# A change to a kernel

A Trainium2 kernel in raw Bass. Each change is traced through the code before it is run; then its result is given, and at the end why.

## The inputs

From the reference program:

~~~python
D_MODEL = 1024
BATCH = 1
SEQ = 512
DEPTH = 1
DEC_BATCH = 8
DEC_SEQ = 8
PAST_LEN = 512
PAGE_SIZE = 128
D_MIX = D_MODEL
C_POOL = D_MIX // 2
POOL_WINDOWS = (2, 4, 8, 16)
POOL_GC = C_POOL // len(POOL_WINDOWS)
POOL_HIST = max(POOL_WINDOWS) - 1
D_ATT = D_MIX - C_POOL
HEAD_DIM = 64
N_HEADS = D_ATT // HEAD_DIM
IDX_HEADS = 8
IDX_DIM = 64
TOPK_MAX = 256
N_BUCKETS = 32
MAX_DISTANCE = 128
D_FF = 4 * D_MODEL
Q_BLOCK = 128
EPS = 1e-6
OFF_Q = C_POOL
OFF_K = OFF_Q + D_ATT
OFF_V = OFF_K + D_ATT
OFF_QI = OFF_V + D_ATT
OFF_KI = OFF_QI + IDX_HEADS * IDX_DIM
OFF_WI = OFF_KI + IDX_DIM
D_IN = OFF_WI + IDX_HEADS
kernel_name = "hybrid_pool_dsa_decoder_step"
_drawn_inputs = setup_inputs
def setup_inputs(seed: int = 0) -> dict:
    key = jax.random.key(seed)
    ks = jax.random.split(key, 24)
    f32 = jnp.float32
    n_pages = PAST_LEN // PAGE_SIZE
    n_phys = (DEC_BATCH * n_pages * 5) // 4
    nrm = lambda k, shape, s: jax.random.normal(k, shape, f32) * s
    page_table = jax.random.permutation(ks[0], n_phys)[:DEC_BATCH * n_pages]
    page_table = page_table.reshape(DEC_BATCH, n_pages).astype(jnp.int32)
    return {
        "x_prompt": nrm(ks[1], (BATCH, SEQ, D_MODEL), 1.0),
        "x_sample": nrm(ks[2], (DEC_BATCH, DEC_SEQ, D_MODEL), 1.0),
        "cache_k": nrm(ks[3], (DEPTH, n_phys, PAGE_SIZE, N_HEADS, HEAD_DIM), 1.0),
        "cache_v": nrm(ks[4], (DEPTH, n_phys, PAGE_SIZE, N_HEADS, HEAD_DIM), 1.0),
        "cache_kidx": nrm(ks[5], (DEPTH, n_phys, PAGE_SIZE, IDX_DIM), 1.0),
        "state_pool": nrm(ks[6], (DEPTH, DEC_BATCH, POOL_HIST, C_POOL), 1.0),
        "page_table": page_table,
        "c_prompt": nrm(ks[7], (BATCH, D_MODEL), 1.0),
        "c_sample": nrm(ks[8], (DEC_BATCH, D_MODEL), 1.0),
        "rel_bias": nrm(ks[9], (N_BUCKETS, N_HEADS), 0.5),
        "ada_w": nrm(ks[10], (DEPTH, D_MODEL, 6 * D_MODEL), 0.3 * D_MODEL ** -0.5),
        "ada_b": nrm(ks[11], (DEPTH, 6 * D_MODEL), 0.02),
        "ln1_pre": 1.0 + nrm(ks[12], (DEPTH, D_MODEL), 0.05),
        "ln1_post": 1.0 + nrm(ks[13], (DEPTH, D_MODEL), 0.05),
        "ln2_pre": 1.0 + nrm(ks[14], (DEPTH, D_MODEL), 0.05),
        "ln2_post": 1.0 + nrm(ks[15], (DEPTH, D_MODEL), 0.05),
        "w_in": nrm(ks[16], (DEPTH, D_MODEL, D_IN), D_MODEL ** -0.5),
        "pool_w": nrm(ks[17], (DEPTH, len(POOL_WINDOWS), POOL_GC, POOL_GC), POOL_GC ** -0.5),
        "pool_scale": 1.0 + nrm(ks[18], (DEPTH, C_POOL), 0.1),
        "w_out": nrm(ks[19], (DEPTH, D_MIX, D_MODEL), D_MIX ** -0.5),
        "w_ff1": nrm(ks[20], (DEPTH, D_MODEL, D_FF), D_MODEL ** -0.5),
        "w_ff2": nrm(ks[21], (DEPTH, D_FF, D_MODEL), D_FF ** -0.5),
    }
def setup_inputs(seed=0):
    import zlib
    import numpy as np
    out = dict(_drawn_inputs(seed))
    spreads = {}
    factors = {'ln1_post': 3.843, 'ln2_pre': 3.854, 'ln2_post': 4.048}
    for name, (base, spread) in spreads.items():
        noise = np.random.default_rng([zlib.crc32(name.encode()), seed]).standard_normal(out[name].shape)
        drawn = base * np.exp(spread * noise) if base else spread * noise
        out[name] = __import__('jax').numpy.asarray(drawn.astype(out[name].dtype))
    for name, factor in factors.items():
        out[name] = (out[name] * factor).astype(out[name].dtype)
    return out
~~~

## The kernel

This version passes the check below. Parts that the changes do not touch are left out, as marked.

~~~python
from contextlib import ExitStack
import numpy as np
import concourse.bass as bass
from concourse import mybir
F32 = mybir.dt.float32
F32R = mybir.dt.float32r
I32 = mybir.dt.int32
ALU = mybir.AluOpType
ACT = mybir.ActivationFunctionType
AX_X = mybir.AxisListType.X
D = 1024
KC = D // 128
TP = 512
NT = TP // 128
DB, DS = 8, 8
TS = DB * DS
PAST, PAGE = 512, 128
NPG = PAST // PAGE
H, HD = 8, 64
# ... lines 20 to 48 left out
def constants():
# ... lines 50 to 70 left out
    sel_t = np.zeros((128, 9)); sel_p = np.zeros((128, 128)); sel_s = np.zeros((128, 64))
# ... lines 72 to 91 left out
    for b in range(DB):
# ... lines 93 to 101 left out
def plan_pieces():
    p = [("ada", i) for i in range(8)]
    p += [("qi", 0), ("qi", 1), ("kiwi", 0), ("k", 0), ("k", 1), ("q", 0), ("u", 0)]
    p += [("u", 1), ("q", 1), ("v", 0), ("v", 1), ("poolw", 0)]
    p += [("ada", i) for i in FILL]
# ... lines 107 to 111 left out
AT = {key: n for n, key in enumerate(PIECES)}
SPLIT = [n for n, key in enumerate(PIECES) if key[0] != "ada"]
NTH = {n: x for x, n in enumerate(SPLIT)}
ADA_NTH = {key[1]: x for x, key in enumerate(key for key in PIECES if key[0] == "ada")}
COL0 = {"qi": OFF_QI, "k": OFF_K, "q": OFF_Q, "u": 0}
ADA_ROW = {i: (i if i < 8 else i - 12 if 12 <= i < 20 else i - 8 if i < 12 else i - 16) for i in range(24)}
def piece_shape(kind):
    if kind in ("ada", "v", "wo", "w2"):
        return 4, 512
    return {"kiwi": (KC, 136), "poolw": (NG, 128)}.get(kind, (KC, 256))
def plan_norms():
# ... lines 123 to 128 left out
        if j:
            squares.append((2, LATE[j - 1]))
            roots.append((2, LATE[j - 1]))
    squares += [(3, t, 0) for t in range(NT + 1)] + [(3, t, 1) for t in LATE]
# ... lines 133 to 138 stand in the diff
        count[bank] += 1
        use[key] = (bank, count[bank])
    take("cT", 3)
    take("rowsT", 4)
    for i in range(1, 8, 2):
        take(("ada", i), i // 2 % 2)
    take(("modT", 0), 3)
    for kc in range(KC):
        take(("hT", 0, kc), 4 + kc % 4)
    take(("hTS", 0), 3)
    for i in range(2):
        take(("qi", 2 * i), 0), take(("qi", 2 * i + 1), 1), take(("qiR", i), 2), take(("qiS", i), 2)
    take("ki", 0), take("kw", 1), take("kiR", 2), take("kiS", 3), take("kiwi", 4)
    take("wiT", 4), take("wiR", 5)
    take("biasrow", 6)
    for t in range(1, NT):
        for h in range(H):
            take(("ix", t, h), (3 if h // 2 % 2 == 0 else 6) + h % 2)
    for j in range(4):
        take(("toep", j), 6 + j % 2)
    take("toepS", 6)
    for bp in range(4):
        take(("kxT", bp), 5)
        take(("ixS", bp), 6), take(("ixSn", bp), 7)
        if bp == 0:
            take("scS", 3), take("scSn", 4)
    take("hist", 5)
    for kind, i in (("k", 0), ("k", 1), ("q", 0), ("u", 0), ("u", 1), ("q", 1)):
        take((kind, 2 * i), 0), take((kind, 2 * i + 1), 1), take((kind + "R", i), 2), take((kind + "S", i), 2)
    for g in range(NG):
        take(("uo", g), 3 + g % 2)
    for t in range(NT + 1):
        take(("kout", t), 5 + t % 2)
    for t in range(NT + 1):
        take(("v", t), 3 + t)
    for g in range(NG):
        take(("pm", g), g % 2), take(("pmS", g), 2)
    for n in range(NT * H + 4):
        if n < NT * H:
            take(("lg", n), 3 + n % 2)
        if n >= 5 and n % 2 == 1:
            take(("pv", (n - 5) // 2), 6 + n // 2 % 2)
        if 2 <= n <= NT * H + 1:
# ... lines 182 to 189 stand in the diff
    for bp in range(4):
        take(("lgS", bp), 3), take(("lgSn", bp), 4)
        take(("pTS", bp), 5), take(("pTSn", bp), 6)
        take(("pvR", bp), 7), take(("pvS", bp), 6)
    for j in range(2):
        take(("gP", 0, j), j), take(("gS", 0, j), 2 + 5 * j)
    for nh in range(2):
        for t in range(NT + 1):
            take(("wo", nh, t), 3 + t)
    for kc in range(KC):
        if kc == 0:
            take(("hTS", 1), 7)
        take(("hT", 1, kc), 3 + kc % 3)
    for j in range(2):
        take(("gP", 1, j), 3 + 2 * j), take(("gS", 1, j), 4 + 2 * j)
    for f in range(QF):
        for i in range(4):
            for u in range(4):
                take(("w1", 8 * f + 2 * i + u // 2, u % 2), (4 * i + u) % 3)
        for nh in range(2):
            for t in range(NT + 1):
                take(("w2", f, nh, t), 3 + t)
# ... lines 212 to 215 left out
def last_use(kind, i):
# ... lines 217 to 220 left out
    return {"ada": ("ada", i), "kiwi": "kiR", "v": ("v", NT), "poolw": ("pmS", NG - 1)}.get(kind) or {
        "wo": ("wo", i // 2, NT), "w2": ("w2", i // 4, i % 4 // 2, NT)}[kind]
def build_program(nc, a, o, spans):
    ctx = ExitStack()
    with ctx:
        def sem(name):
            return ctx.enter_context(nc.semaphore(name))
        psum = [ctx.enter_context(nc.psum_tensor(f"bank{i}", [128, 512], F32)) for i in range(8)]
        def sb(name, shape, dt=F32, stack=ctx):
            return stack.enter_context(nc.sbuf_tensor(name, shape, dt))
# ... lines 231 to 233 left out
        first = ExitStack()
        act_hi = sb("act_hi", [128, KC, TP], F32R, first)
        q_s = sb("q_s", [128, 4, TS], stack=first)
        k_s = sb("k_s", [128, 4, TS], stack=first)
# ... lines 238 to 245 left out
        mod_rows = sb("mod_rows", [128, 2048])
        mod_t = sb("mod_t", [128, 4 * KC, 9])
        over = ExitStack()
        turned_hi = sb("turned_hi", [128, 3, TP], F32R, over)
        over.close()
        stage_room = sb("stage", [128, 4 * HN])
        stage = stage_room[:, 0:2 * TP].rearrange("p (a n) -> p a n", a=2)
# ... lines 253 to 255 left out
        rows_t = sb("rows_t", [128, 52])
# ... lines 257 to 261 left out
        def cc(name, rows=128):
            x, y = spans[name]
            return cst[0:rows, x:y]
# ... lines 265 to 267 left out
        x_in = sb("x_in", [128, NT + 1, D], stack=head)
        x_nrm = sb("x_nrm", [128, NT + 1, D], stack=head)
        c_in = sb("c_in", [9, D], stack=head)
        rows_in = sb("rows_in", [52, 128], stack=head)
# ... lines 272 to 282 left out
        toep = sb("toep", [128, H, 256], stack=mix)
        score = [None] + [sb(f"score{t}", [128, 128 * (t + 1)], stack=mix) for t in range(1, NT)]
        pages = sb("pages", [128, 2, NPG, 512], stack=mix)
        score_and_v = sb("score_and_v", [128, LS], stack=mix)
        score_s, v_s = score_and_v[0:TS, :], score_and_v[TS:2 * TS, 0:512]
        probs = sb("probs", [128, 3, TP], stack=mix)
        rows = probs[:, :, :].rearrange("p a n -> p (a n)")[:, 0:2 * UW].rearrange("p (a n) -> p a n", a=2)
        toep_s = sb("toep_s", [128, 136], stack=mix)
        small = sb("small", [128, 21], stack=mix)
        top8, zero1 = small[:, 0:8], small[:, 20:21]
        soft = small[:, 8:20].rearrange("p (m n) -> p m n", n=4)
        near = sb("near", [128, 2, TP], stack=mix)
# ... lines 295 to 301 left out
        hist_t = slots[:, NG * UW:NG * (UW + DB * HIST)].rearrange("p (g n) -> p g n", g=NG)
        hist_in = pages[0:DB * HIST, 1, NPG - 1, :]
# ... lines 304 to 308 left out
        kiwi = sb("kiwi", [128, NT + 1, 72], stack=mix)
        wi = sb("wi", [128, NT + 1, 8], stack=mix)
        table = sb("table", [1, 32], I32, mix)
# ... lines 312 to 324 stand in the diff
        hid_lo = sb("hid_lo", [128, 8, TP], F32R, mlp)
        hid_s = sb("hid_s", [128, 8, 2 * TS], F32R, mlp)
        x_res = sb("x_res", [128, NT + 1, D], stack=mlp)
        out_t = sb("out_t", [128, NT + 1, D], stack=mlp)
        gate_p = sb("gate_p", [128, D], stack=mlp)
        gate_s = sb("gate_s", [TS, D], stack=mlp)
        ln_post = sb("ln_post", [128, D], stack=mlp)
        half_s = sb("half_s", [TS, 512], stack=mlp)
        gated_right = sb("gated_right", [128, 2, 512], stack=mlp)
# ... lines 334 to 342 left out
                return self[name]
        S = Signals()
        stage_out = [sem("stage_out0"), sem("stage_out1")]
# ... lines 346 to 352 stand in the diff
            eng.wait_ge(bank_full[b], n)
            return psum[b]
        def free(ins, key):
            ins.then_inc(bank_free[USE[key][0]], 1)
        def evacuated(eng, key):
            b, n = USE[key]
            eng.wait_ge(bank_free[b], n)
# ... lines 360 to 383 left out
        ada = a["ada_w"][0].rearrange("(c p) n -> p c n", p=128)
# ... lines 385 to 387 left out
        ck = a["cache_k"][0].rearrange("g p h d -> g p (h d)")
        cv = a["cache_v"][0].rearrange("g p h d -> g p (h d)")
# ... lines 390 to 395 left out
        N_AT = NT * H
# ... lines 397 to 399 left out
        def head_output(out, m):
            p = m // 2
            first = (2 * p % 3 < (2 * p + 1) % 3) == (m % 2 == 0)
            r = slice(64 * (m % 2), 64 * (m % 2) + 64)
            return out[r, 0:128] if first else out[r, 128:256]
        def turned_out(out, hh):
            first = out[64 * hh:64 * hh + 64, 16 * hh:16 * hh + DS]
# ... lines 407 to 421 left out
        def _(sp):
            def load_piece(n):
# ... lines 424 to 427 left out
                elif before:
                    sp.wait_ge(lo_ready, NTH[before[-1]] + 1)
# ... lines 430 to 433 left out
                if kind == "ada":
                    x = 512 * (i // 2)
                    sp.dma_start(v, ada[:, half, x:x + 512]).then_inc(s, 16)
                elif kind == "v":
                    sp.dma_start(v, w_in[:, half, OFF_V:OFF_QI]).then_inc(s, 16)
                elif kind in COL0:
                    x = COL0[kind] + 256 * i
                    sp.dma_start(v, w_in[:, :, x:x + 256]).then_inc(s, 16)
                elif kind == "kiwi":
                    sp.dma_start(v[:, :, 0:64], w_in[:, :, OFF_KI:OFF_WI]).then_inc(s, 16)
                    sp.dma_start(v[:, :, 64:128], w_in[:, :, OFF_KI:OFF_WI]).then_inc(s, 16)
                    sp.dma_start(v[:, :, 128:136], w_in[:, :, OFF_WI:D_IN]).then_inc(s, 16)
                elif kind == "poolw":
                    sp.dma_start(v, a["pool_w"][0].rearrange("g p n -> p g n")).then_inc(s, 16)
                elif kind == "wo":
                    nh = i // 2
                    sp.dma_start(v, w_o[:, half, 512 * nh:512 * nh + 512]).then_inc(s, 16)
                elif kind == "w1":
                    sp.dma_start(v, w_1[:, :, 256 * i:256 * i + 256]).then_inc(s, 16)
                else:
                    f, nh, k = i // 4, i % 4 // 2, 4 * (i % 2)
                    sp.dma_start(v, w_2[:, 8 * f + k:8 * f + k + 4, 512 * nh:512 * nh + 512]).then_inc(s, 16)
            sp.dma_start(c_in[0:1, :], a["c_prompt"]).then_inc(S["c_in_landed"], 16)
            sp.dma_start(c_in[1:9, :], a["c_sample"]).then_inc(S["c_in_landed"], 16)
            sp.dma_start(cst[:], a["consts"]).then_inc(S["consts_in"], 16)
            for n in range(2):
                load_piece(n)
            sp.dma_start(x_in[:, 0:NT, :], xp).then_inc(S["x_landed"], 16)
            sp.dma_start(x_in[0:TS, NT, :], xs).then_inc(S["x_landed"], 16)
# ... lines 463 to 465 left out
            sp.wait_ge(S["table_in"], 16)
            for n in range(AT[("k", 0)], AT[("ada", 12)] + 2):
                load_piece(n)
                for i in range(len(page), min(len(page) + 4, DB * NPG)):
                    page.append(sp.value_load(table[0:1, i:i + 1], min_val=0, max_val=ck.shape[0] - 1))
            def load_pages(b, cache, rooms, landed):
                x = b % len(rooms)
                for g in range(NPG):
                    sp.dma_start(rooms[x][:, g, :],
                                 cache[bass.ds(page[b * NPG + g], 1)].rearrange("o p n -> (o p) n"))\
                        .then_inc(landed[x], 16)
            sp.wait_ge(S["pool_lo"], NG)
            for b in range(2):
                load_pages(b, ck, k_rooms, k_page_in)
            for n in range(AT[("ada", 12)] + 2, AT[("wo", 0)]):
# ... lines 481 to 494 stand in the diff
                load_pages(b, ck, k_rooms, k_page_in)
            full(sp, ("pvR", 0))
            for b in (4, 5):
                load_pages(b, cv, v_rooms, v_page_in)
            full(sp, ("KT", 4, 3))
            load_pages(7, ck, k_rooms, k_page_in)
            full(sp, ("pvR", 1))
            for b in (6, 7):
                load_pages(b, cv, v_rooms, v_page_in)
# ... lines 504 to 507 left out
            for j, t in enumerate(LATE):
                for nh in range(2):
                    s = slice(512 * nh, 512 * nh + 512)
                    sp.wait_ge(S["y_ok"], 2 * j + nh + 1)
                    if t < NT:
                        sp.dma_start(yp[:, t, s], x_res[:, t, s]).then_inc(S["y_out"], 16)
                    else:
                        sp.dma_start(ys[:, s], x_res[0:TS, t, s]).then_inc(S["y_out"], 16)
            sp.wait_ge(S["y_out"], 16 * 2 * (NT + 1))
        @block.gpsimd
        def _(pool):
# ... lines 519 to 533 left out
            for i in range(DB * NPG):
                page = pool.value_load(table[0:1, i:i + 1], min_val=0, max_val=ck.shape[0] - 1)
                b, g = divmod(i, NPG)
                pool.dma_start(kidx_pages[:, 2 * NPG * (b // 2) + 2 * g + b % 2, :], cx[bass.ds(page, 1)].rearrange("o p d -> (o p) d"))\
# ... lines 538 to 555 left out
            for g in range(NG):
# ... lines 557 to 561 left out
                link(nc.gpsimd.tensor_copy(u[:, 16 + TP:].rearrange("p (b s) -> p b s", b=DB)[:, :, 1:1 + HIST],
                                           hist_t[:, g, :].rearrange("p (b i) -> p b i", b=DB)))
# ... lines 564 to 566 left out
                for lev in range(g + 1):
# ... lines 568 to 570 left out
                    ins = nc.gpsimd.tensor_tensor(dst[:, lo:UW], src[:, lo:UW], src[:, lo - sh:UW - sh], ALU.add)
# ... lines 572 to 578 left out
            for b in range(DB):
                pool.dma_start(o["pool_s"][0, b, HIST - DS:HIST, :], near[b * DS:(b + 1) * DS, 0, :])\
                    .then_inc(S["state_out"], 16)
            pool.wait_ge(S["state_out"], 16 * (1 + DB))
            for t in range(NT):
                L = 128 * (t + 1)
                w = min(L, 256)
                mask = cc("causal") if t == 0 else score[t]
# ... lines 587 to 589 left out
                for h in range(H):
# ... lines 591 to 595 left out
                    if n >= 2:
                        evacuated(pool, ("lg", n - 2))
                    if h < 2 and L > w:
                        link(nc.gpsimd.tensor_copy(near[:, n % 2, 0:L - w], mask[:, 0:L - w]))
                    nc.gpsimd.tensor_tensor(near[:, n % 2, L - w:L], toep[:, h, 256 - w:256], mask[:, L - w:L],
                                            ALU.add).then_inc(S["near_ok"], 1)
            evacuated(pool, ("ada", 11))
            pool.dma_start(mod_rows[9:10, 0:1024], a["ada_b"][:, 2048:3072]).then_inc(S["bias_in"], 16)
# ... lines 604 to 610 stand in the diff
            link(nc.gpsimd.memset(q_pad[:], 0.0))
            for hh in range(2):
                for b2 in range(2):
                    for c in range(4):
                        r, x = slice(64 * hh, 64 * hh + 64), 16 * hh + DS * b2
                        nc.gpsimd.tensor_copy(q_pad[r, c, b2::2, x:x + DS],
# ... lines 617 to 620 left out
            pool.dma_start(ln_post[:], a["ln1_post"].to_broadcast([128, D])).then_inc(S["gain_in"], 16)
# ... lines 622 to 624 left out
            pool.dma_start(ln_post[:], a["ln2_post"].to_broadcast([128, D])).then_inc(S["gain_in"], 16)
# ... lines 626 to 628 left out
            for n in (stores, stores + 1):
                pool.wait_ge(stage_out[n % 2], 16 * (n // 2))
            pool.wait_ge(S["outs"], 16 * 4)
        @block.tensor
        def _(pe):
            uses = [0] * 8
            def claim(key):
                b, n = USE[key]
                uses[b] += 1
                assert n == uses[b], key
                if n > 1:
                    pe.wait_ge(bank_free[b], n - 1)
                return psum[b]
            def done(ins, key):
                ins.then_inc(bank_full[USE[key][0]], 1)
# ... lines 644 to 647 left out
            def mm(out, lhsT, rhs, start, stop):
                return nc.tensor.matmul(out, lhsT, rhs, start=start, stop=stop, skip_group_check=True)
            def turn(out, in_, k, start=True, stop=True):
                return nc.tensor.transpose(out, in_, cc("ident")[0:k, 0:k])
# ... lines 652 to 654 left out
            for kc in range(KC):
                last = turn(t_[:, 9 * kc:9 * kc + 9], c_in[:, 128 * kc:128 * kc + 128], 9)
# ... lines 657 to 659 left out
            def modulation(i):
                n = AT[("ada", i)]
                pe.wait_ge(raw_landed[raw_slot(n)], landed_at[n])
                r = raw_piece(n).rearrange("p (c n) -> p c n", c=4)
                if i % 2 == 0:
                    mod_bank[0] = claim(("ada", i + 1))
                out = mod_bank[0]
                for k4 in range(4):
                    last = mm(out[32 * k4:32 * k4 + 32, :], c_pad[:, 4 * (i % 2) + k4, :], r[:, k4, :],
                              i % 2 == 0, i % 2 == 1)
                if i % 2:
# ... lines 671 to 684 stand in the diff
            def turned_rows(k, src):
                out = claim(("hTS", k))
                for kc in range(KC):
                    last = turn(out[:, TS * kc:TS * kc + TS], src[0:TS, NT, 128 * kc:128 * kc + 128], TS)
                done(last, ("hTS", k))
            def turned_chunk(k, src, kc):
                out = claim(("hT", k, kc))
                for t in range(NT):
                    last = turn(out[:, 128 * t:128 * t + 128], src[:, t, 128 * kc:128 * kc + 128], 128)
# ... lines 694 to 696 left out
            out = claim(("modT", 0))
            turned_quarter(out, 0)
            modulation(4)
            turned_quarter(out, 1)
            modulation(5)
            pe.wait_ge(S["small_in"], 96)
            done(turn(claim("rowsT")[:, 0:52], rows_in[:, :], 52), "rowsT")
            modulation(6)
            turned_quarter(out, 2)
# ... lines 706 to 709 left out
            done(turned_quarter(out, 3), ("modT", 0))
# ... lines 711 to 741 left out
            def project_steps(kind, i):
                hi, lo, both = piece(kind, i)
                for j in range(2):
                    key, cols = (kind, 2 * i + j), slice(128 * j, 128 * j + 128)
# ... lines 746 to 840 left out
            pe.wait_ge(S["kidx_in"], 16 * DB * NPG)
# ... lines 842 to 936 left out
            for g in range(NG):
                last = turn(out[:, 120 * g:120 * g + 120], hist_in[:, 128 * g:128 * g + 128], 120)
            done(last, "hist")
            project("u", 1)
            def turn_keys():
# ... lines 942 to 944 left out
                for t in range(NT + 1):
                    out = claim(("kout", t))
                    for c in range(4):
# ... lines 948 to 951 left out
                        else:
                            last = turn(y[0:TS, :], k_s[:, c, :], 128)
                    done(last, ("kout", t))
            def turn_channels(g):
                out = claim(("uo", g))
                turn(out[:, 0:128], u_t[:, g, 16 + TP - 128:16 + TP], 128)
                done(turn(out[0:TS, 128:256], new_u[:, TS * g:TS * g + TS], 128), ("uo", g))
# ... lines 959 to 969 left out
            def pool_maps(g):
# ... lines 971 to 975 left out
                for key, cols in ((("pm", g), slice(0, TP)), (("pmS", g), slice(TP, TP + TS))):
                    out = claim(key)[:, 0:cols.stop - cols.start]
                    mm(out, wh, pt_hi[:, cols], True, False)
                    mm(out, wh, pt_lo[:, cols], False, False)
# ... lines 980 to 986 stand in the diff
                    two_heads([("lg", n), ("lg", n + 1)], q_hi, q_lo, lambda r, c: k_hi[r, c, 0:L],
                              lambda r, c: k_lo[r, c, 0:L], c, slice(128 * t, 128 * t + 128), L)
                if n >= 5 and n % 2 == 1:
# ... lines 990 to 995 left out
                    out = claim(("pv", p))[:, 0:256].rearrange("p (x n) -> p x n", x=2)
# ... lines 997 to 1002 left out
                    done(last, ("pv", p))
                if 2 <= n <= N_AT + 1:
                    m = n - 2
                    pe.wait_ge(S["probs_ok"], m + 1)
                    out = claim(("pT", m))
                    for kb in range(m // H + 1):
                        last = turn(out[:, 128 * kb:128 * kb + 128], probs[:, m % 3, 128 * kb:128 * kb + 128], 128)
# ... lines 1010 to 1025 stand in the diff
            evacuated(pe, ("kS", 1))
            def sample_logits(bp):
                out, new = claim(("lgS", bp)), claim(("lgSn", bp))
                ex = expand[:, 128 * bp:128 * bp + 128]
                mm(out[:, :], ex, score_s[:, 0:PAST], True, False)
                mm(new[:, 0:DS], ex, score_s[:, PAST:LS], True, False)
                for b2 in range(2):
                    for c in range(4):
                        b = 2 * bp + b2
                        evacuated(pe, ("KT", b, c))
                        last1 = mm(out[32 * c:32 * c + 32, :], q_pad[:, c, b, :], k_t[:, b2, c, :], False, b2 == 1)
                for b2 in range(2):
                    for c in range(4):
                        b = 2 * bp + b2
                        last2 = mm(new[32 * c:32 * c + 32, 0:DS], q_pad[:, c, b, :], k_s[:, c, b * DS:(b + 1) * DS], False, b2 == 1)
                done(last1, ("lgS", bp))
                done(last2, ("lgSn", bp))
            def turn_sample_probs(bp):
                pe.wait_ge(S["prob_new"], bp + 1)
                out = claim(("pTS", bp))
                for g in range(NPG):
                    last = turn(out[:, 128 * g:128 * g + 128], rows[:, bp % 2, 128 * g:128 * g + 128], 128)
                done(last, ("pTS", bp))
                done(turn(claim(("pTSn", bp))[0:64, 0:128], p_new[:, :], 128), ("pTSn", bp))
            def sample_values(bp):
# ... lines 1051 to 1053 left out
                for b2 in range(2):
                    y = slice(128 * b2, 128 * b2 + 128)
                    room = (2 * bp + b2) % 4
                    pe.wait_ge(v_page_in[room], 16 * NPG * (bp // 2 + 1))
# ... lines 1058 to 1064 stand in the diff
                done(last, ("pvR", bp))
            def turn_sample_output(bp):
                evacuated(pe, ("pvR", bp))
                out = claim(("pvS", bp))
                for b2 in range(2):
                    last = turn(out[:, 128 * b2:128 * b2 + 128], pv_rows[:, 128 * b2:128 * b2 + 128], 128)
                done(last, ("pvS", bp))
            sample_logits(0)
            turn_pages(2)
            turn_pages(3)
            for bp in range(4):
# ... lines 1076 to 1079 left out
                if bp < 2:
                    turn_pages(2 * bp + 4)
                    turn_pages(2 * bp + 5)
                turn_sample_output(bp)
            def gates(k):
                for j in range(2):
                    r = mod_rows[:, 1024 * k + 512 * j:1024 * k + 512 * j + 512]
                    done(mm(claim(("gP", k, j))[:, :], cc("sel_p"), r, True, True), ("gP", k, j))
                    done(mm(claim(("gS", k, j))[0:TS, :], cc("sel_s"), r, True, True), ("gS", k, j))
# ... lines 1089 to 1092 left out
            evacuated(pe, ("pv", N_AT // 2 - 1))
# ... lines 1094 to 1101 left out
            def hidden_units(p):
# ... lines 1103 to 1117 left out
                for j, x in units:
                    key = ("w1", 2 * p + j, x)
# ... lines 1120 to 1156 left out
        def _(act):
# ... lines 1158 to 1164 left out
            def run(out, in_, func=ACT.Copy, **kw):
                return nc.scalar.activation(out, in_, func, **kw)
            squared = [0]
            def square(key, src, acc):
                n, r = SQUARE[key], rows_of(key[1])
# ... lines 1170 to 1179 left out
            def root(k, t):
# ... lines 1181 to 1189 left out
                run(rstd[0:r, x:x + 1], ss[0:r, x:x + 1], ACT.Sqrt, scale=1.0 / D, bias=more).then_inc(S["root_ok"], 1)
            def turned_hidden(k):
                act.wait_ge(S["mod_ok"], 2 * (k + 1))
                if k:
                    act.wait_ge(S["hs_staged"], 2)
                    run(tok_hi[:, :, :, HP:HN], stage_s[:, :, :].rearrange("p c (x t) -> p c x t", x=2)).then_inc(S["hs_hi"], 1)
                for kc in range(KC):
                    out = full(act, ("hT", k, kc))
                    n = k * KC + kc
                    if k * KC + kc >= 2:
                        act.wait_ge(S["h_low"], n - 1)
                    free(run(stage[:, kc % 2, :], out[:, :], ACT.Identity,
                             scale=mod_t[:, 16 * k + 8 + kc, 0:1], bias=mod_t[:, 16 * k + kc, 0:1]), ("hT", k, kc))
                    evacuated(act, ("hT", k, kc))
                    if k:
                        run(tok_hi[:, kc, :, 0:HP], stage[:, kc % 2, :].rearrange("p (x n) -> p x n", x=2)).then_inc(S["h_hi"], 1)
                    else:
                        run(act_hi[:, kc, :], stage[:, kc % 2, :]).then_inc(S["h_hi"], 1)
                if k == 0:
                    act.wait_ge(S["hs_staged"], 1)
                    run(act_s[:, :, 0:TS], stage_s[:, :, :]).then_inc(S["hs_hi"], 1)
            act.wait_ge(S["pad_zero2"], 1)
            act.wait_ge(S["sums_zero"], 1)
            out = full(act, "cT")
            free(run(c_pad[:, :, 0:9], out[:, 0:72].rearrange("p (c m) -> p c m", m=9)), "cT")
# ... lines 1215 to 1221 stand in the diff
            act.wait_ge(S["x_landed"], 32)
            for t in range(NT + 1):
                square((0, t), x_in[0:rows_of(t), t, :], sum_of(0, t))
            for t in range(NT + 1):
# ... lines 1226 to 1228 left out
            free(run(rows_t[:, :], full(act, "rowsT")[:, 0:52]), "rowsT")
            hi_until(AT[("qi", 0)] + 1)
            modulation(7)
            turned_hidden(0)
# ... lines 1233 to 1261 left out
            run(ident_r[:, :], cc("ident")).then_inc(S["ident_ok"], 1)
# ... lines 1263 to 1311 left out
            staged = [0]
            def stage_copy(out, r):
                n = staged[0]
                if n >= 2:
                    act.wait_ge(stage_out[n % 2], 16 * (n // 2))
                staged[0] += 1
                return n, run(stage[0:r, n % 2, :], out)
            def store(n, r, dst):
                act.dma_start(dst, stage[0:r, n % 2, :]).then_inc(stage_out[n % 2], 16)
# ... lines 1321 to 1326 left out
            def u_tail(i, out):
                run(new_u[:, 2 * TS * i:2 * TS * i + 2 * TS], out[:, 0:2 * TS])
                free(run(u_t[:, 2 * i:2 * i + 2, 16 + TP:].rearrange("p a (b s) -> p a b s", b=DB)[:, :, :, SEG - DS:],
                         out[:, 0:2 * TS].rearrange("p (a b t) -> p a b t", a=2, b=DB)), ("uS", i))
# ... lines 1331 to 1353 left out
            for g in range(NG):
# ... lines 1355 to 1359 left out
                run(pt_hi[:, TP:TP + TS].rearrange("p (b t) -> p b t", b=DB),
                    src[:, 16 + TP:].rearrange("p (b s) -> p b s", b=DB)[:, :, SEG - DS:]).then_inc(S["pool_hi"], 1)
# ... lines 1362 to 1368 left out
                store(n, 128, heads(o["v_p"][0, 0, 128 * g:128 * g + 128]))
                for key, dst in ((("pm", g), act_hi[:, g, :]), (("pmS", g), act_s[:, g, 0:TS])):
                    out = full(act, key)
                    n = dst.shape[1]
# ... lines 1373 to 1380 stand in the diff
                    for m in (n - 6, n - 5):
                        t, h = m // H, m % H
                        r = slice(64 * (h % 2), 64 * (h % 2) + 64)
                        run(act_hi[r, 4 + h // 2, 128 * t:128 * t + 128], head_output(out, m)).then_inc(S["o_hi"], 1)
                if n < N_AT:
                    L = 128 * (n // H + 1)
                    evacuated(act, ("lg", n))
                    run(probs[:, n % 3, 0:L], probs[:, n % 3, 0:L], ACT.Exp, bias=soft[:, n % 3, 1:2], scale=-1.0,
                        accum_out=soft[:, n % 3, 2:3]).then_inc(S["exps"], 1)
                if 2 <= n <= N_AT + 1:
# ... lines 1391 to 1396 stand in the diff
                if n == 0:
                    hi_until(AT[("poolw", 0)] + 3)
                if 3 <= n <= N_AT + 1 and n % 2 == 1:
# ... lines 1400 to 1402 left out
            def keep_keys(b, c):
                out = full(act, ("KT", b, c))
                if b >= 2:
                    full(act, ("lgS", b // 2 - 1))
                free(run(k_t[:, b % 2, c, :], out[:, :]), ("KT", b, c))
            for b in range(2):
                keep_keys(b, 0), keep_keys(b, 2)
            def sample_exp(bp):
                evacuated(act, ("lgSn", bp))
                run(rows[:, bp % 2, 0:LS], rows[:, bp % 2, 0:LS], ACT.Exp, bias=soft[:, bp % 2, 1:2], scale=-1.0,
                    accum_out=soft[:, bp % 2, 2:3]).then_inc(S["exp_s"], 1)
# ... lines 1414 to 1417 left out
            for bp in range(4):
# ... lines 1419 to 1421 left out
                free(run(p_t[:, 0:4, :], out[:, :].rearrange("p (g n) -> p g n", g=NPG)), ("pTS", bp))
                free(run(p_t[64:128, 4, :], full(act, ("pTSn", bp))[0:64, 0:128]), ("pTSn", bp))
# ... lines 1424 to 1436 left out
            def keep_tokens(kind, f, nh, copy, low, last_piece):
# ... lines 1438 to 1440 left out
                out = full(act, (kind, *f, nh, NT))
                if low >= 1:
                    prev = ("wo", 0, NT) if low == 1 else ("wo", 1, NT) if low == 2 else ("w2", (low - 3) // 2, (low - 3) % 2, NT)
                    evacuated(act, prev)
                run(half_s[:, :], out[TS:2 * TS, :]).then_inc(S["low_rows"], 1)
                hi_until(last_piece + 3)
            hi_until(AT[("wo", 0)] + 3)
            for t in range(NT):
                square((1, t, 0), full(act, ("wo", 0, t))[:, :], left_sum(1, t))
            keep_tokens("wo", (), 0, False, 0, AT[("wo", 1)])
            evacuated(act, ("wo", 0, NT))
            square((1, NT, 0), out_t[0:TS, NT, 0:512], left_sum(1, NT))
# ... lines 1453 to 1470 left out
            turned_hidden(1)
# ... lines 1472 to 1504 left out
        def _(dve):
# ... lines 1506 to 1514 left out
            def scaled_minus(out, x, scale, hi):
                return nc.vector.scalar_tensor_tensor(out, x, scale, hi.bitcast(F32), ALU.mult, ALU.subtract)
            nc.vector.memset(c_pad[:], 0.0).then_inc(S["pad_zero2"], 1)
            nc.vector.memset(zero1, 0.0)
# ... lines 1519 to 1525 left out
            def normalise(k, t, dst, src):
                r = rows_of(t)
                nc.vector.tensor_scalar(dst[0:r, t, :], src[0:r, t, :], rstd_of(k, t), None, ALU.mult)\
# ... lines 1529 to 1534 stand in the diff
                evacuated(dve, "rowsT")
# ... lines 1536 to 1545 stand in the diff
                dims = [128, KC, DB, DS]
                shape = dict(b=DB)
                st = stage_s[:, :, :].rearrange("p c (b t) -> p c b t", b=DB)
                free(nc.vector.tensor_tensor(st, out[:, :].rearrange("p (c b t) -> p c b t", c=KC, b=DB),
                                             m[:, 8:16, :].unsqueeze(3).to_broadcast(dims), ALU.mult), ("hTS", k))
                evacuated(dve, ("hTS", k))
                nc.vector.tensor_tensor(st, st, m[:, 0:8, :].unsqueeze(3).to_broadcast(dims), ALU.add)\
# ... lines 1553 to 1571 left out
            turned_hidden(0)
# ... lines 1573 to 1583 left out
            nc.vector.tensor_scalar(wi[:, 0:NT, :], kiwi[:, 0:NT, 64:72], H ** -0.5, None, ALU.mult)
            nc.vector.tensor_scalar(wi[0:TS, NT, :], kiwi[0:TS, NT, 64:72], H ** -0.5, None, ALU.mult).then_inc(S["wi_ok"], 1)
# ... lines 1586 to 1619 left out
            def choose(buf, n_sel):
# ... lines 1621 to 1627 left out
                nc.vector.tensor_scalar(buf, buf, TAKEN, NEG, ALU.not_equal, ALU.mult).then_inc(S["chosen"], 1)
# ... lines 1629 to 1648 left out
            free(nc.vector.tensor_tensor(score_s[:, PAST:LS], full(dve, "scSn")[0:TS, 0:DS], cc("newmask", TS), ALU.add), "scSn")
# ... lines 1650 to 1658 left out
            for g in range(NG):
# ... lines 1660 to 1663 left out
                link(nc.vector.tensor_tensor(sums[:, 16:32], sums[:, 16:32], cc("invcnt")[:, 16 * g:16 * g + 16], ALU.mult))
                nc.vector.tensor_tensor(u[:, 16:32], sums[:, 16:32], u[:, 16:32], ALU.subtract)
                nc.vector.scalar_tensor_tensor(u[:, 32:UW], sums[:, 32:UW], 1.0 / WINDOWS[g], u[:, 32:UW],
                                               ALU.mult, ALU.subtract).then_inc(S["pooled"], 1)
            lo_until(AT[("v", 0)] + 3)
            for g in range(NG):
# ... lines 1670 to 1672 left out
                minus(pt_lo[:, TP:TP + TS].rearrange("p (b t) -> p b t", b=DB),
                      src[:, 16 + TP:].rearrange("p (b s) -> p b s", b=DB)[:, :, SEG - DS:],
                      pt_hi[:, TP:TP + TS].rearrange("p (b t) -> p b t", b=DB)).then_inc(S["pool_lo"], 1)
                dve.wait_ge(S["v_staged"], g + 1)
                free(minus(qiv_lo[:, g, :], full(dve, ("v", g))[:, :], qiv_hi[:, g, :]), ("v", g))
                sc = rows_t[:, 16 + g:17 + g]
                dve.wait_ge(S["mixed_hi"], 2 * g + 1)
                free(scaled_minus(act_lo[:, g, :], full(dve, ("pm", g))[:, :], sc, act_hi[:, g, :]), ("pm", g))
                dve.wait_ge(S["mixed_hi"], 2 * g + 2)
                free(scaled_minus(act_s[:, g, TS:2 * TS], full(dve, ("pmS", g))[:, 0:TS], sc, act_s[:, g, 0:TS]), ("pmS", g))
# ... lines 1683 to 1690 stand in the diff
                    dve.wait_ge(S["near_ok"], n + 1)
                    if n >= 3:
                        full(dve, ("pT", n - 3))
                    free(nc.vector.tensor_tensor_reduce(probs[:, n % 3, 0:L], out[:, 0:L], near[:, n % 2, 0:L], -1.0, ABOVE,
                                                        ALU.add, ALU.min, soft[:, n % 3, 1:2]), ("lg", n))
                if 3 <= n <= N_AT + 2:
# ... lines 1697 to 1700 left out
                if 1 <= n <= N_AT:
# ... lines 1702 to 1704 left out
                    link(nc.vector.reciprocal(soft[:, m % 3, 3:4], soft[:, m % 3, 2:3]))
                    nc.vector.tensor_scalar(probs[:, m % 3, 0:L], probs[:, m % 3, 0:L], soft[:, m % 3, 3:4], None,
                                            ALU.mult).then_inc(S["probs_ok"], 1)
                if n >= 6 and n % 2 == 0:
                    for m in (n - 6, n - 5):
# ... lines 1710 to 1713 left out
                        ins = minus(act_lo[r, 4 + h // 2, tok], head_output(full(dve, ("pv", m // 2)), m),
                                    act_hi[r, 4 + h // 2, tok])
                    free(ins, ("pv", m // 2))
                if n < N_AT:
# ... lines 1718 to 1720 left out
            def keep_keys(b):
                for c in (1, 3):
                    out = full(dve, ("KT", b, c))
                    if b >= 2:
                        full(dve, ("lgS", b // 2 - 1))
                    free(nc.vector.tensor_copy(k_t[:, b % 2, c, :], out[:, :]), ("KT", b, c))
            keep_keys(0)
            keep_keys(1)
            def sample_peaks(bp):
                out = full(dve, ("lgS", bp))
                s = soft[:, bp % 2, :]
# ... lines 1732 to 1734 left out
                link(nc.vector.tensor_tensor_reduce(rows[:, bp % 2, 0:far], out[:, 0:far], zero1[:, :].to_broadcast([128, far]),
                                                    -1.0, ABOVE, ALU.add, ALU.min, s[:, 2:3]))
                free(nc.vector.tensor_tensor_reduce(rows[:, bp % 2, far:PAST], out[:, far:PAST], toep_s[:, 0:PAST - far],
                                                    -1.0, s[:, 2:3], ALU.add, ALU.min, s[:, 3:4]), ("lgS", bp))
# ... lines 1739 to 1741 left out
            def sample_probs(bp):
# ... lines 1743 to 1748 left out
                nc.vector.tensor_tensor(p_new[:, :].rearrange("p (b t) -> p b t", b=DB),
                                        rows[:, bp % 2, PAST:LS].unsqueeze(1).to_broadcast([128, DB, DS]),
                                        cc("own")[:, DB * bp:DB * bp + DB].unsqueeze(2).to_broadcast([128, DB, DS]),
                                        ALU.mult).then_inc(S["prob_new"], 1)
# ... lines 1753 to 1779 left out
            def left_means(k):
                x = (NT + 1) * (k // 2)
                dve.wait_ge(S["squares"], SQUARE[k, NT, 0] + 1)
                nc.vector.tensor_scalar(mean_left[:, x:x + NT + 1], ss_left[:, x:x + NT + 1], 1.0 / D, EPS,
                                        ALU.mult, ALU.add).then_inc(S["half_mean"], 1)
# ... lines 1785 to 1829 left out
            for f in range(QF):
                for i in range(4):
                    p = 4 * f + i
                    for n in (2 * p, 2 * p + 1):
# ... lines 1834 to 1836 left out
                        nc.vector.tensor_tensor(st, st, st, ALU.mult).then_inc(S["w1_squared"], 1)
# ... lines 1838 to 1903 left out
~~~

## The check

Each version is built for the chip and then run in the instruction-level simulator with its race detector on. The run must end, and the outputs must be finite and agree with the reference within bounds. A version can fail by a data race, a semaphore race, a deadlock, NaN or inf, wrong values, a read of memory that it has not written, or a refusal by the build. The simulator fills memory that was never written with NaN and refuses most reads of bytes that still belong to an earlier tile.

## Change 1, to the kernel above

~~~diff
--- before.py
+++ after.py
@@ -133,6 +133,7 @@
     roots += [(3, t) for t in LATE]
     return {key: n for n, key in enumerate(squares)}, {key: n for n, key in enumerate(roots)}
 SQUARE, ROOT = plan_norms()
+MOD_AT = (7, 11, 15, 19)
 def plan_banks():
     use, count = {}, [0] * 8
     def take(key, bank):
@@ -182,8 +183,8 @@
             take(("pT", n - 2), 5 if n % 2 else 2)
         if n >= 2 and n % 4 == 0 and n <= NT * H:
             take(("ada", FILL[n // 2 - 1]), n // 4 % 2)
-        if n == 17:
-            take(("modT", 1), 2)
+        if n in MOD_AT:
+            take(("modT", 1, MOD_AT.index(n)), (MOD_AT.index(n) + 1) % 2)
     for b in range(DB):
         for c in range(4):
             take(("KT", b, c), (4 * b + c) % 3)
@@ -312,13 +313,15 @@
         relb = toep[0:NB, 0, 0:H]
         mix.close()
         dec = ExitStack()
-        v_pages = sb("v_pages", [128, 4, NPG, 512], stack=dec)
+        v_pages = sb("v_pages", [128, 3, NPG, 512], stack=dec)
         k_more = sb("k_more", [128, NPG, 512], stack=dec)
-        q_pad = sb("q_pad", [128, 4, DB, 32], stack=dec)
+        v_more = sb("v_more", [128, NPG, 512], stack=dec)
         k_t = sb("k_t", [128, 2, 4, PAST], stack=dec)
         p_t = sb("p_t", [128, 5, 128], stack=dec)
         p_new = sb("p_new", [128, 64], stack=dec)
         pv_rows = sb("pv_rows", [128, 256], stack=dec)
+        spare = sb("spare", [128, 576], stack=dec)
+        q_pad = sb("q_pad", [128, 4, DB, 32], stack=dec)
         dec.close()
         mlp = ExitStack()
         hid_hi = sb("hid_hi", [128, 8, TP], F32R, mlp)
@@ -346,7 +349,7 @@
         k_page_in = [sem(f"k_page_in{i}") for i in range(3)]
         v_page_in = [sem(f"v_page_in{i}") for i in range(4)]
         k_rooms = [pages[:, 0, :, :], pages[:, 1, :, :], k_more[:, :, :]]
-        v_rooms = [v_pages[:, i, :, :] for i in range(4)]
+        v_rooms = [v_pages[:, 0, :, :], v_pages[:, 1, :, :], v_pages[:, 2, :, :], v_more[:, :, :]]
         block = ctx.enter_context(nc.Block())
         def full(eng, key):
             b, n = USE[key]
@@ -481,14 +484,17 @@
                 load_piece(n)
             full(sp, ("lg", N_AT - 2))
             full(sp, ("lg", N_AT - 1))
-            for b in range(4):
+            load_pages(2, ck, k_rooms, k_page_in)
+            for b in range(2):
                 load_pages(b, cv, v_rooms, v_page_in)
             load_piece(AT[("wo", 0)])
+            full(sp, ("KT", 0, 3))
+            load_pages(3, ck, k_rooms, k_page_in)
+            load_pages(2, cv, v_rooms, v_page_in)
+            full(sp, ("KT", 1, 3))
+            load_pages(4, ck, k_rooms, k_page_in)
             full(sp, ("pv", N_AT // 2 - 1))
-            load_pages(2, ck, k_rooms, k_page_in)
-            for b in (3, 4):
-                full(sp, ("KT", b - 3, 3))
-                load_pages(b, ck, k_rooms, k_page_in)
+            load_pages(3, cv, v_rooms, v_page_in)
             load_piece(AT[("wo", 1)])
             for b in (5, 6):
                 full(sp, ("KT", b - 3, 3))
@@ -604,7 +610,8 @@
             evacuated(pool, ("ada", 23))
             pool.dma_start(mod_rows[9:10, 1024:2048], a["ada_b"][:, 5120:6144]).then_inc(S["bias_in"], 16)
             evacuated(pool, ("qS", 1))
-            full(pool, ("pv", N_AT // 2 - 1))
+            evacuated(pool, ("lg", N_AT - 2))
+            evacuated(pool, ("lg", N_AT - 1))
             link(nc.gpsimd.tensor_copy(expand.rearrange("p (b h n) -> p b h n", b=4, h=H),
                                        cc("ident", TS)[:, 0:TS].rearrange("p (b n) -> p b n", b=4).unsqueeze(2)
                                        .to_broadcast([TS, 4, H, 2 * DS])))
@@ -671,14 +678,8 @@
                     done(last, ("ada", i))
                 else:
                     last.then_inc(S["ada_half"], 1)
-            def turned_modulation(k):
-                evacuated(pe, ("ada", 7 + 12 * k))
-                out = claim(("modT", k))
-                for j in range(16):
-                    last = mm(out[:, 9 * j:9 * j + 9], mod_rows[:, 128 * j:128 * j + 128], cc("sel_t"), True, True)
-                done(last, ("modT", k))
-            def turned_quarter(out, g):
-                evacuated(pe, ("ada", 2 * g + 1))
+            def turned_quarter(out, g, first=0):
+                evacuated(pe, ("ada", first + 2 * g + 1))
                 for j in range(4 * g, 4 * g + 4):
                     last = mm(out[:, 9 * j:9 * j + 9], mod_rows[:, 128 * j:128 * j + 128], cc("sel_t"), True, True)
                 return last
@@ -980,7 +981,16 @@
                     done(mm(out, wl, pt_hi[:, cols], False, True), key)
             by_token("v", 0, ("v",), act_hi, act_lo, act_s, between=pool_maps)
             evacuated(pe, ("q", 3))
+            def turn_pages(b, blocks=range(4)):
+                pe.wait_ge(k_page_in[b % 3], 16 * NPG * (b // 3 + 1))
+                for c in blocks:
+                    out = claim(("KT", b, c))
+                    for g in range(NPG):
+                        last = turn(out[:, 128 * g:128 * g + 128], k_rooms[b % 3][:, g, 128 * c:128 * c + 128], 128)
+                    done(last, ("KT", b, c))
             for n in range(N_AT + 4):
+                if n == N_AT + 3:
+                    turn_pages(0, range(3))
                 if n < N_AT and n % 2 == 0:
                     t, c = n // H, n % H // 2
                     L = 128 * (t + 1)
@@ -1010,16 +1020,10 @@
                     done(last, ("pT", m))
                 if 2 <= n <= N_AT and n % 2 == 0:
                     modulation(FILL[n // 2 - 1])
-                if n == 17:
-                    turned_modulation(1)
-            def turn_pages(b):
-                pe.wait_ge(k_page_in[b % 3], 16 * NPG * (b // 3 + 1))
-                for c in range(4):
-                    out = claim(("KT", b, c))
-                    for g in range(NPG):
-                        last = turn(out[:, 128 * g:128 * g + 128], k_rooms[b % 3][:, g, 128 * c:128 * c + 128], 128)
-                    done(last, ("KT", b, c))
-            turn_pages(0)
+                if n in MOD_AT:
+                    key = ("modT", 1, MOD_AT.index(n))
+                    done(turned_quarter(claim(key), key[2], 12), key)
+            turn_pages(0, range(3, 4))
             turn_pages(1)
             pe.wait_ge(S["padded"], 16)
             pe.wait_ge(S["chosen"], NT)
@@ -1058,7 +1062,7 @@
                     for g in range(NPG):
                         for c in range(4):
                             r, v = slice(32 * c, 32 * c + 32), slice(128 * c, 128 * c + 128)
-                            mm(out[r, y], p_t[:, g, r], v_pages[:, room, g, v], g == 0, False)
+                            mm(out[r, y], p_t[:, g, r], v_rooms[room][:, g, v], g == 0, False)
                     for c in range(4):
                         r, v = slice(32 * c, 32 * c + 32), slice(128 * c, 128 * c + 128)
                         last = mm(out[r, y], p_t[64:128, 4, r], v_s[:, v], False, True)
@@ -1215,7 +1219,7 @@
             def modulation(i):
                 out = full(act, ("ada", i))
                 if i in (13, 9):
-                    full(act, ("modT", 0 if i == 13 else 1))
+                    full(act, ("modT", 0) if i == 13 else ("modT", 1, 3))
                 x = 256 * (ADA_ROW[i] - 1)
                 free(run(mod_rows[:, x:x + 512], out[:, :]), ("ada", i))
             modulation(1)
@@ -1373,8 +1377,7 @@
                     run(dst, out[:, 0:n], scale=rows_t[:, 16 + g:17 + g]).then_inc(S["mixed_hi"], 1)
             run(tmp_s[:, :], full(act, ("v", NT))[TS:2 * TS, :]).then_inc(S["v_low_rows"], 1)
             hi_until(AT[("v", 1)] + 3)
-            for k in (staged[0], staged[0] + 1):
-                act.wait_ge(stage_out[k % 2], 16 * (k // 2))
+            run(soft[:, 0, 0:1], zero1[:, :], ACT.Exp)
             for n in range(N_AT + 5):
                 if n >= 6 and n % 2 == 0:
                     out = full(act, ("pv", (n - 6) // 2))
@@ -1391,6 +1394,9 @@
                     m = n - 2
                     L = 128 * (m // H + 1)
                     out = full(act, ("pT", m))
+                    if m == 0:
+                        for k in (staged[0], staged[0] + 1):
+                            act.wait_ge(stage_out[k % 2], 16 * (k // 2))
                     if m >= 3:
                         full(act, ("pv", (m - 3) // 2))
                     run(turned_hi[:, m % 3, 0:L], out[:, 0:L]).then_inc(S["pt_hi_ok"], 1)
@@ -1529,6 +1535,16 @@
                     .then_inc(S["normed"], 1)
             for t in range(NT + 1):
                 normalise(0, t, x_nrm, x_in)
+            def add_bias(k, g, key):
+                m = mod_t[:, 16 * k + 4 * g:16 * k + 4 * g + 4, :]
+                bias = rows_t[:, 20 + 16 * k + 4 * g:24 + 16 * k + 4 * g].unsqueeze(2).to_broadcast([128, 4, 9])
+                return nc.vector.tensor_tensor(m, full(dve, key)[:, 36 * g:36 * g + 36].rearrange("p (j m) -> p j m", m=9),
+                                               bias, ALU.add)
+            def scale_gains(k):
+                m = mod_t[:, 16 * k + 8:16 * k + 16, :]
+                gain = rows_t[:, 8 * k:8 * k + 8].unsqueeze(2).to_broadcast([128, 8, 9])
+                nc.vector.scalar_tensor_tensor(m, m, 1.0, gain, ALU.add, ALU.mult).then_inc(S["mod_ok"], 2)
+                dve.wait_ge(S["mod_ok"], 2 * (k + 1))
             def turned_hidden(k):
                 out = full(dve, ("modT", k))
                 m = mod_t[:, 16 * k:16 * k + 16, :]
@@ -1536,10 +1552,7 @@
                 bias = rows_t[:, 20 + 16 * k:36 + 16 * k].unsqueeze(2).to_broadcast([128, 16, 9])
                 free(nc.vector.tensor_tensor(m, out[:, 0:144].rearrange("p (j m) -> p j m", m=9), bias, ALU.add), ("modT", k))
                 evacuated(dve, ("modT", k))
-                gain = rows_t[:, 8 * k:8 * k + 8].unsqueeze(2).to_broadcast([128, 8, 9])
-                nc.vector.scalar_tensor_tensor(m[:, 8:16, :], m[:, 8:16, :], 1.0, gain, ALU.add, ALU.mult)\
-                    .then_inc(S["mod_ok"], 2)
-                dve.wait_ge(S["mod_ok"], 2 * (k + 1))
+                scale_gains(k)
             def stage_rows(k):
                 out = full(dve, ("hTS", k))
                 m = mod_t[:, 16 * k:16 * k + 16, 1:9]
@@ -1683,8 +1696,12 @@
             dve.wait_ge(S["v_low_rows"], 1)
             free(nc.vector.tensor_tensor(v_s, full(dve, ("v", NT))[0:TS, :], tmp_s[:, :], ALU.add), ("v", NT))
             for n in range(N_AT + 5):
-                if n == 18:
-                    turned_hidden(1)
+                if n - 1 in MOD_AT:
+                    g = MOD_AT.index(n - 1)
+                    free(add_bias(1, g, ("modT", 1, g)), ("modT", 1, g))
+                    evacuated(dve, ("modT", 1, g))
+                    if g == 3:
+                        scale_gains(1)
                 if n < N_AT:
                     L = 128 * (n // H + 1)
                     out = full(dve, ("lg", n))
~~~

### Trace

1. Hunks in order.
- `MOD_AT` is added. `plan_banks` splits `("modT",1)` (bank 2) into four quarters on banks 1, 0, 1, 0.
- `dec`: `v_pages` shrinks to 3 rooms, `v_more` and `spare` are new, `q_pad` goes last. `v_rooms[3]` becomes `v_more`.
- SP: order of K and V page loads.
- Pool: the wait before `expand`/`q_pad` becomes `evacuated` on the last two `lg`.
- PE: `turned_quarter` gains `first`; `turn_pages` gains `blocks` and partly runs at n = 35; values read `v_rooms`.
- ACT: `full` key for ada 9, a dummy Exp, and the `stage_out` waits move to m == 0.
- DVE: `add_bias` and `scale_gains`; bias is added at n = 8, 12, 16, 20.

2. Bank order for the quarters. On PE, `modulation` claims at n = 2, 6, 10, 14, 18, 22 the pairs that the plan takes at 4 (bank 1), 8 (0), 12 (1), 16 (0), 20 (1), 24 (0). Quarters are claimed at 7 (bank 1), 11 (0), 15 (1), 19 (0). Bank 1 is thus claimed 2, 7, 10, 15, 18 and planned 4, 7, 12, 15, 20. Bank 0 is claimed 6, 11, 14, 19, 22 and planned 8, 11, 16, 19, 24. Both orders agree, so `assert n == uses[b]` holds. Bank 2 loses one use in both plan and code.

3. Are the rows ready? The old call at n = 17 waited for ada 19, consistent with FILL starting 12..19. Quarter 0 waits ada 13 (finished at n = 4), quarter 1 ada 15 (8), quarter 2 ada 17 (12), quarter 3 ada 19 (16). ACT puts them at x = 0, 512, 1024, 1536, since `ADA_ROW` is 1, 3, 5, 7. Quarter g reads columns 512g to 512g+511. Match.

4. Is `mod_rows` overwritten early? ada 9 has row 1, so x = 0; ACT first waits `full(("modT",1,3))`. The Trainium skill's TensorE page says matmuls complete in program order, so that count covers the earlier quarters. ada 11, 21 and 23 follow on ACT. The wait needs PE n = 19, while ada 9 is finished at n = 20. The quarter at PE n = 19 adds only a wait for ada 19, due before that on ACT. No cycle.

5. DVE side. `add_bias` g reads PSUM columns 36g..36g+35; PE wrote 9j for j = 4g..4g+3, the same 36. It writes `mod_t[16+4g : 20+4g]`. Each is followed by `evacuated`, so `scale_gains(1)` at n = 20 reads landed data, quarters 2 and 3 included. `mod_ok` rises 2 to 4 as before. DVE n = 8 waits for PE n = 7, which needs probs 5, produced at DVE n = 6. PE n = 10 then needs the bank 1 release from DVE n = 8. It flows. One PSUM input per instruction is legal.

6. Early key turning. At n = 35 PE claims KT(0,0), (0,1), (0,2) on banks 0, 1, 2. Their last users are the ada pairs of n = 32 and n = 28 and pT of n = 32, evacuated by ACT and DVE without needing n = 35 of PE. The fourth block needs bank 0 back from ACT `keep_keys(0,0)`, after ACT's n = 36, which needs pv 15, issued before the fourth block. KT(1,*) on banks 1, 2, 0, 1 follows the same consumers. No deadlock.

7. Layout of `dec` in bytes, relative to its base. Before: v_pages 0–32768, k_more to 40960, q_pad to 45056, k_t to 61440, p_t to 64000, p_new to 64256, pv_rows to 65280. After: v_pages 0–24576, k_more to 32768, v_more to 40960, k_t to 57344, p_t to 59904, p_new to 60160, pv_rows to 61184, spare to 63488, q_pad to 67584. Old `load_pages(b, cv)` for b = 0..3 after the last `lg` shows 0–32768 is dead then. New v rooms 0..2 and k_more sit exactly there and load after the same waits. v_more takes the old k_more bytes and waits, as that did, for `full(pv 15)`.

8. k_t now covers 40960–45056 too, formerly q_pad's. ACT and DVE write k_t after their loops, where both waited on pv 15, the last reader of prompt values. The rest of p_t, p_new and pv_rows lies inside old dec bytes and is written later still.

9. Does q_pad at 63488–67584 touch live data under its earlier wait? The mix buffers before `toep` are left out, so the base cannot be formed. Its 4096 bytes fit into the three scores (1024 + 1536 + 2048 = 4608), and a 2304-byte spare reads as placing it there. Scores are read by Pool for `near`, whose results DVE consumed before releasing the last `lg`; that closes it if so placed. `expand` is also placed in left-out lines.

10. Later overlay: in mlp, x_res spans 36864–57344. It now covers half of v_more, a room read until pvR 3; before it covered k_more, q_pad and k_t, which are all dead by lgSn 3. If the x_res load waits only for lgSn 3 this would race. Its wait is in left-out lines, so it stays an open risk.

11. SP order. K page 2 goes to k_more after lg; K 3 to room 0 after KT(0,3); K 4 to room 1 after KT(1,3); 5 and 6 follow KT 2 and 3. Each k_page_in count of 64 was consumed before the next load to that room starts, so no shared in-flight count. V 2 and 3 arrive before pair 1 needs them; SP waits at KT(1,3) and pv 15 need only earlier PE work. Rooms 2 and 3 reload after pvR 1.

12. ACT. turned_hi aliases the stage through `over`; its first write is m == 0, and the moved `stage_out` waits stand right before it, with `staged[0]` unchanged in the printed loop. The dummy Exp writes `soft[:,0,0:1]`, a column the printed loops never use (1, 2, 3 only). `zero1` was set by DVE near the start; many later DVE increments have been waited on by ACT. The Exp operands are SBUF fp32, legal.

13. Weighing: banks, counts, aliases and waits agree wherever lines are printed. The riskiest new access is the Pool write to q_pad under the looser wait, closed by the evacuation of both last `lg` banks, provided it lies over the scores. Second is v_more under x_res. No certain fault follows; the forecast is a pass, with a data race as the alternative.

Verdict before the run: it passes the check (chance of passing: 74 in 100).

### Result

The version passed the check.

## Why change 1 passed

A near version failed with a data race:

~~~text
RaceCondition: Single-core race (core 0)
WRITE(turned_hi) without proper synchronization with prior op READ(stage) that updates stage_out0 to 80, but this WRITE only waited on stage_out0 >= 64. The prior op is SDMA packets on HWDGE queue of Activation (qActDynamicHW) engines 0,1,2,3,4,5,6,7,8,9,10,11,12,13,14,15 (#8 on engine 0).
Prior Instruction I-6908 : ACT DMACopy wait:S[v_staged]>=4 out=[dt.float32@out_v_p_set+196608:[[512, 128], [1, 512]]] in=[dt.float32@stage_set:[[1152, 128], [1, 512]]] queue=qActDynamicHW mode=Copy oob_is_err=True cce_op=AluOpType.bypass single_packet=False ant_dge_precooked=True  update:S[stage_out0]+=16
[cut]
~~~

From that version to this one:

~~~diff
--- before.py
+++ after.py
@@ -321,5 +321,5 @@
         p_new = sb("p_new", [128, 64], stack=dec)
         pv_rows = sb("pv_rows", [128, 256], stack=dec)
-        spare = sb("spare", [128, 1088], stack=dec)
+        spare = sb("spare", [128, 576], stack=dec)
         q_pad = sb("q_pad", [128, 4, DB, 32], stack=dec)
         dec.close()
@@ -1395,4 +1395,7 @@
                     L = 128 * (m // H + 1)
                     out = full(act, ("pT", m))
+                    if m == 0:
+                        for k in (staged[0], staged[0] + 1):
+                            act.wait_ge(stage_out[k % 2], 16 * (k // 2))
                     if m >= 3:
                         full(act, ("pv", (m - 3) // 2))
@@ -1448,6 +1451,4 @@
                 run(half_s[:, :], out[TS:2 * TS, :]).then_inc(S["low_rows"], 1)
                 hi_until(last_piece + 3)
-            for k in (staged[0], staged[0] + 1):
-                act.wait_ge(stage_out[k % 2], 16 * (k // 2))
             hi_until(AT[("wo", 0)] + 3)
             for t in range(NT):
~~~

The easiest place to break is the moved drain of the stage stores. `over.close()` lets `stage` take the bytes of `turned_hi`, so ACT's first `run(turned_hi[:, m % 3, 0:L], out[:, 0:L])` can overwrite rows that a store DMA is still reading. Change 1 removes the two waits before the loop and puts them under `if m == 0:`, directly ahead of that first write.

The near version has no such waits there; its loop over `stage_out` stands only before `hi_until(AT[("wo", 0)] + 3)`, long after. Its message names the pair: the copy I-6908 into `out_v_p`, source `stage_set`, raises `stage_out0` to 80, while the write of `turned_hi` had waited only for 64. That 64 fits `stage_copy` at n = 8, which asks 16 * (8 // 2). The store of n = 8 is the fifth on slot 0, so it ends at 80, and `staged[0]` is then 9. The restored loop takes k = 9 and 10: `stage_out1` >= 64 and `stage_out0` >= 80, which covers both slots.

The rule comes from the code's aliasing and from the message; the Trainium skill's DMA page adds that data has landed only at the full increment, so an earlier count proves nothing about this store.

The trace in hindsight. The forecast was right. Step 12 closed the place where the near version failed: alias, first write at m == 0, waits ahead of it; it did not count 9 stores or the needed 80. The bank order of step 2, the byte offsets of step 7 and the `x_res` span 36864–57344 of step 10 recount the same. Step 9 rests on a guess: the base of `dec` against the scores is not printed. Step 10 rests on a left-out wait. The pass settles both doubts for the simulator: no race on `q_pad` or on `v_more` under `x_res` was reported. Step 13 ranked these two above the stage drain. The effect on a chip was not run.

To carry over. When a wait for outstanding store DMAs is moved, find the first write to any buffer sharing the stored bytes and check that the wait still precedes it with the last store's full count.
